# A change to a kernel

A Trainium2 kernel in Tile. Each change is traced through the code before it is run; then its result is given, and at the end why.

## The inputs

From the reference program:

~~~python
D_MODEL = 1024
BATCH = 1
SEQ = 512
DEPTH = 2
CHUNK = 64
Q_BLOCK = 128
RMS_EPS = 1e-6
ROPE_THETA = 500000.0
MLA_ROPE_THETA = 10000.0
MACARON_WEIGHT = 0.5
N_MOD = 9
D_FF = 2816
FOX_HEADS = 8
FOX_HD = 64
FOX_GATE_BIAS = 3.0
DSA_HEADS = 8
DSA_HD = 64
DSA_ROT = DSA_HD // 4
IDX_HEADS = 4
IDX_HD = 64
IDX_ROT = IDX_HD // 4
DSA_TOPK_MAX = 256
MLA_HEADS = 8
MLA_NOPE = 128
MLA_ROPE = 64
MLA_V = 128
MLA_Q_LORA = 384
MLA_KV_LORA = 256
MLA_DOWN = MLA_Q_LORA + MLA_KV_LORA + MLA_ROPE
HYB_SIZES = (FOX_HEADS * FOX_HD, FOX_HEADS * FOX_HD, FOX_HEADS * FOX_HD, FOX_HEADS,
             DSA_HEADS * DSA_HD, DSA_HEADS * DSA_HD, DSA_HEADS * DSA_HD,
             IDX_HEADS * IDX_HD, IDX_HEADS, IDX_HD)
HYB_IN = sum(HYB_SIZES)
HYB_OUT = FOX_HEADS * FOX_HD + DSA_HEADS * DSA_HD
N_EVEN = (DEPTH + 1) // 2
N_ODD = DEPTH // 2
DEPTH_2 = 1
ATTN_GROUPS = ((128, 1), (512, 4), (2048, 16))
N_ATTN_GROUPS = len(ATTN_GROUPS)
HEADS_PER_GROUP = 6
HEAD_DIM = 64
SSD_CONV = 4
def setup_inputs(seed=0):
    out = dict(first_inputs(seed))
    for name, value in second_inputs(seed + 1).items():
        if name != "x":
            out[name + "_2"] = value
    return out
def setup_inputs(seed=0):
    import zlib
    import numpy as np
    out = dict(_drawn_inputs(seed))
    spreads = {}
    factors = {'norm_g': 5.323,
     'fox_b_f': 3.7,
     'mla_q_norm': 8.0,
     'mla_kv_norm': 8.0,
     'rel_bias_2': 8.0,
     'ln1_g_2': 3.216,
     'b_gate_2': 8.0,
     'ssd_conv_b_2': 4.394,
     'ssd_norm_w_2': 6.08,
     'ln2_g_2': 4.465,
     'ffn_conv_b_2': 4.56,
     'final_g_2': 25.507,
     'ssd_d_2': 37.02}
    for name, (base, spread) in spreads.items():
        noise = np.random.default_rng([zlib.crc32(name.encode()), seed]).standard_normal(out[name].shape)
        drawn = base * np.exp(spread * noise) if base else spread * noise
        out[name] = __import__('jax').numpy.asarray(drawn.astype(out[name].dtype))
    for name, factor in factors.items():
        out[name] = (out[name] * factor).astype(out[name].dtype)
    return out
~~~

## The kernel

This version passes the check below. Parts that the changes do not touch are left out, as marked.

~~~python
import math
from contextlib import ExitStack
import numpy as np
import concourse.bass as bass
import concourse.tile as tile
from concourse import mybir
F32 = mybir.dt.float32
F32R = mybir.dt.float32r
BF16 = mybir.dt.bfloat16
I32 = mybir.dt.int32
AF = mybir.ActivationFunctionType
OP = mybir.AluOpType
# ... lines 13 to 15 left out
T = 512
D = 1024
# ... lines 18 to 224 left out
HALF = (slice(0, T // 2), slice(T // 2, T))
class Norm:
    def __init__(self, k, h, a, sh, inner, pool=None):
        self.k, self.h, self.a, self.sh, self.inner = k, h, a, sh, inner
        self.ssq = [k.big.tile([P, T], F32, name="ssq")]
        if inner:
            self.ssq.append(pool.tile([P, T], F32, name="ssq1"))
        self.rows = self.ssq
        self.last = [[] for _ in self.ssq]
        self.late = KD
        self.X = None
        self.state = {}
    def add(self, c, sl):
        nc = self.k.nc
        for i, ssq in enumerate(self.ssq):
            kw = {"scale": self.inner(c)} if i else {}
            if c == 0:
                nc.scalar.activation(ssq[:, sl], self.h[:, c, sl], AF.Square, **kw)
            else:
                q = self.k.t()
                nc.scalar.activation(q[:, sl], self.h[:, c, sl], AF.Square, **kw)
                if c >= self.late:
                    self.last[i].append(q)
                else:
                    nc.vector.tensor_tensor(ssq[:, sl], ssq[:, sl], q[:, sl], op=OP.add)
    def stats(self, j):
        k, nc = self.k, self.k.nc
        p = k.pq()
        n = len(self.ssq)
        for i, ssq in enumerate(self.ssq):
            k.colsum(p, 64 * i, [ssq] + self.last[i], HALF[j])
            self.last[i].clear()
        self.R = k.t()
        if n == 1:
            k.spread(self.R, k.rsqrt(k.by_token(p, 2, D), 2), 2)
            return
        vt = k.t()
        nc.vector.transpose(vt[:, :128], p[:, :128])
        both = k.s(4)
        nc.vector.tensor_scalar(both[:, 2:], vt[:, 0:64:32], 1.0 / D, EPS, op0=OP.mult, op1=OP.add)
        nc.vector.tensor_scalar(both[:, :2], vt[:, 64:128:32], 1.0 / D, None, op0=OP.mult)
        nc.vector.scalar_tensor_tensor(both[:, :2], both[:, 2:], EPS, both[:, :2], op0=OP.mult, op1=OP.add)
        k.spread(self.R, k.rsqrt(both, 4), 4)
    def row(self, j):
        k = self.k
        p = k.pq()
        for i, row in enumerate(self.rows):
            k.along(p, 256 * i, self.R, 64 * len(self.rows), 64 * i, 64)
            k.nc.scalar.activation(row[:, HALF[j]], p[:, 256 * i:256 * i + 256], AF.Copy)
    def u(self, sl, upto):
        k, nc = self.k, self.k.nc
        if self.X is None:
            self.X = k.new_x()
        us = self.state.setdefault(sl.start, {})
        def first(c):
            if c >= KD or c in us:
                return
            us[c] = u = k.t()
            nc.vector.scalar_tensor_tensor(u[:, sl], self.h[:, c, sl], self.a(c), self.rows[0][:, sl], op0=OP.mult, op1=OP.mult)
        for c in range(min(upto, KD - 1) + 1):
            if us.get(c, 0) is None:
                continue
            first(c)
            first(c + 1)
            hi, lo = self.X[0][:, c, sl], self.X[1][:, c, sl]
            k.hi_shifted(hi, us[c][:, sl], self.sh and self.sh(c))
            first(c + 2)
            k.lo_shifted(lo, us[c][:, sl], hi, self.sh and self.sh(c))
            us[c] = None
    def more(self):
        k, nc = self.k, self.k.nc
        for c in range(KD):
            q = k.t()
            nc.vector.tensor_tensor(q, self.h[:, c, :], self.rows[1], op=OP.mult)
            nc.scalar.activation(self.h[:, c, :], q, AF.Copy, scale=self.inner(c))
            yield TILE_NS / 4
class Lazy:
    def __init__(self, make):
        self.make, self.it = make, None
    def __call__(self):
        self.it = self.it or self.make()
        return self.it
    @property
    def X(self):
        return self.it.X
class Final(Norm):
# ... lines 311 to 323 stand in the diff
    def __init__(self, tc, dr, ctx):
        self.tc, self.nc, self.dr, self.ctx = tc, tc.nc, dr, ctx
        self.lin = {}
        self.order = []
        for l in linears():
            l.base = len(self.order)
            self.lin[l.name] = l
            self.order += [(l.name, j) for j in range(l.nt)]
        self.raw, self.spl = {}, {}
        self.loaded = self.high = self.split = self.low = 0
        self.sides = []
    def pool(self, name, bufs=1, space=None, ctx=None):
        kw = {} if space is None else {"space": space}
        return (ctx or self.ctx).enter_context(self.tc.tile_pool(name=name, bufs=bufs, **kw))
    def setup(self):
        nc = self.nc
        self.cst = self.pool("cst")
        self.wp = self.pool("wp", bufs=self.NRAW)
        self.wh = self.pool("wh", bufs=self.NSPL)
        self.big = self.pool("big")
        self.tmp = self.pool("tmp", bufs=6)
        self.tiny = self.pool("tiny", bufs=8)
        self.ps = self.pool("ps", bufs=3, space=PSUM)
        self.qs = self.pool("qs", bufs=5, space=PSUM)
        self.ctx.enter_context(self.tc.manual_schedule())
        self.vcol, n = {}, 0
        for name, (c, _) in vectors().items():
            self.vcol[name] = n
            n += c
        self.vec = self.cst.tile([P, n], F32, name="vec")
        nc.gpsimd.dma_start(self.vec, self.dr["vec"])
        self.ones = self.cst.tile([P, P], F32, name="ones")
        nc.vector.memset(self.ones, 1.0)
        self.ccol, n = {}, 0
        for name, x in constants().items():
            self.ccol[name] = (n, x.shape[1])
            n += x.shape[1]
        self.ident = self.const("ident")
        self.rope_c = self.const("rope")
        self.identb = self.const("ident", BF16)
        self.causal = self.const("causal", BF16)
        self.chunk = self.const("chunk", BF16)
        self.cst.tile([P, 8], F32, name="line")
    def const(self, name, dt=F32, pool=None):
        a, n = self.ccol[name]
        t = (pool or self.cst).tile([P, n], dt, name="c_" + name + str(dt)[-2:])
        self.nc.gpsimd.dma_start(t, self.dr["cst"][:, a:a + n])
        return t
    def v(self, name, c, n=1):
        o = self.vcol[name] + c
        return self.vec[:, o:o + n]
    def vc(self, name, off=0):
        return lambda c: self.v(name, off + c)
    def t(self, shape=(P, T), dt=F32):
        return self.tmp.tile(list(shape), dt, name="t")
    def s(self, n=1):
        return self.tiny.tile([P, n], F32, name=f"s{n}")
    def pm(self):
        return self.ps.tile([P, T], F32, name="pm")
    def pq(self):
        return self.qs.tile([P, T], F32, name="pq")
    def _load(self):
        g = self.loaded
        name, j = self.order[g]
        t = self.wp.tile([P, 8 * P], F32, name="wraw")
        self.nc.sync.dma_start(t, self.dr["w_" + name][j])
        self.raw[g] = t
        self.loaded += 1
    def _hi(self):
        g = self.high
        if self.loaded <= g:
            self._load()
        hi = self.wh.tile([P, 8 * P], F32R, name="whi")
        self.nc.scalar.activation(hi, self.raw[g], AF.Copy)
        self.spl[g] = (hi,)
        self.high += 1
    def _split(self):
        g = self.split
        if self.high <= g:
            self._hi()
# ... lines 404 to 483 left out
    def hi_lo(self, hi, lo, src):
        nc = self.nc
        nc.scalar.activation(hi, src, AF.Copy)
# ... lines 487 to 503 left out
    def rstd1(self, ssq, n):
        p = self.pq()
        self.colsum(p, 0, [ssq], slice(0, T))
        v = self.by_token(p, 4, n)
        R = self.t()
        self.spread(R, self.rsqrt(v, 4), 4)
        return R
    def rstd2(self, R):
        pb = self.pq()
        self.along(pb, 0, R, P, 0, P)
        return pb
    def colsum(self, p, at, xs, sl):
        w = (sl.stop - sl.start) // 4
        for i, x in enumerate(xs):
            for q in range(4):
                self.nc.tensor.matmul(p[32 * q:32 * q + 32, at:at + w], self.ones[:, :32],
                                      x[:, sl.start + q * w:sl.start + q * w + w],
# ... lines 521 to 527 left out
    def spread(self, R, r, m):
        d = self.ident.rearrange("p (q b) -> p q b", b=32)
        self.nc.vector.tensor_tensor(R[:, :128 * m].rearrange("p (q a b) -> p q a b", q=4, b=32),
                                     d[:, :, None, :].to_broadcast([P, 4, m, 32]),
                                     r[:, None, :, None].to_broadcast([P, 4, m, 32]), op=OP.mult)
    def along(self, pb, at, R, n, r0, w):
        self.nc.tensor.matmul(pb[:, at:at + 4 * w].rearrange("p (q b) -> p q b", b=w), self.ones,
                              R[:, :4 * n].rearrange("p (q b) -> p q b", b=n)[:, :, r0:r0 + w], start=True, stop=True)
# ... lines 536 to 548 left out
    def hi_shifted(self, hi, src, sh):
        if sh is None:
            self.nc.scalar.activation(hi, src, AF.Copy)
# ... lines 552 to 558 left out
    def scaled(self, n, src, r, a, dst):
# ... lines 560 to 565 left out
        for c in range(n):
# ... lines 567 to 569 left out
            nc.scalar.activation(hi, us[c], AF.Copy)
# ... lines 571 to 574 left out
    def bridge(self, tail, nm, head, lead=None, xs=None):
# ... lines 576 to 578 left out
        if lead:
            source, room, wait, split = lead
            out = [self.pm(), self.pm(), self.pm(), self.pq()]
# ... lines 582 to 617 left out
        def half(sl, c):
            po = self.pm()
            for i in range(nk):
                self.use(lin, (c if sl is HALF[1] else n0) * nk + (i if sl is HALF[1] else 0))
                self.mm3(po[:, sl], self.blk(lin, c * nk + i), (xs[i][0][:, sl], xs[i][1][:, sl]), i == 0, i == nk - 1)
# ... lines 623 to 625 left out
            resid(c, po, sl)
            nm.add(c, sl)
        A, B = HALF
        for c in range(n0, KD):
            half(A, c)
        todo += [[3000, lambda: nm.stats(0)], [6600, lambda: nm.row(0)],
# ... lines 632 to 635 left out
        if head is None:
            nm.stats(1)
            nm.row(1)
# ... lines 639 to 642 left out
        out = [self.pm(), self.pq(), self.pq(), self.pq()]
        nm.u(A, KD - 1)
        todo += [[2600, lambda: nm.stats(1)], [8000, lambda: nm.row(1)], [8000, lambda: nm.u(B, 1)]]
        for j, sl in enumerate(HALF):
            for k in range(KD):
# ... lines 648 to 652 left out
                for i in range(4):
                    self.use(hl, b0 + (4 * k + i if j else 0))
                    self.mm3(out[i][:, sl], self.blk(hl, b0 + 4 * k + i), (X[0][:, k, sl], X[1][:, k, sl]),
# ... lines 656 to 659 left out
    def swiglu(self, tag, X, h, gate, nm, head):
        nc = self.nc
        with ExitStack() as st:
            hp = self.pool("hid" + tag, ctx=st)
            def resid(c, po, sl):
                nc.vector.scalar_tensor_tensor(h[:, c, sl], po[:, sl], gate(c), h[:, c, sl], op0=OP.mult, op1=OP.add)
# ... lines 666 to 740 left out
    def begin(self):
# ... lines 742 to 762 left out
        row = self.rstd(nm.ssq[0], D)
        make(0)
        nc.scalar.activation(nm.rows[0], row, AF.Copy)
        out = [self.pq(), self.pq(), self.pq(), self.pm(), self.pm(), self.pm(), self.pq(), self.pq()]
        lin = self.lin["f00u0"]
        X = nm.X = self.new_x()
        for c in range(KD):
# ... lines 770 to 772 left out
            nc.vector.scalar_tensor_tensor(u, h[:, c, :], nm.a(c), nm.rows[0], op0=OP.mult, op1=OP.mult)
# ... lines 774 to 828 left out
    def softplus(self, out, x, t):
# ... lines 830 to 832 left out
        nc.scalar.activation(e, e, AF.Exp, scale=-1.0)
# ... lines 834 to 845 left out
    def attend(self, units, logits, peak, scale, value, width, done, ns, ready=lambda u: True):
# ... lines 847 to 849 left out
        for i in range(n + 2):
            while i < n and not ready(units[i][0]):
                yield ns
            if i < n:
                u, nk = units[i]
                for e in range(2):
                    L[i, e] = self.pq()
                logits(u, [L[i, 0], L[i, 1]], nk)
            if 0 <= i - 2 < n:
                u, nk = units[i - 2]
                po = self.pq()
# ... lines 861 to 873 left out
            if 0 <= i - 1 < n:
                u, nk = units[i - 1]
                for e in range(2):
                    pt = self.pq()
# ... lines 878 to 881 left out
                    nc.scalar.activation(PT[i - 1, e][:, :nk * P], pt[:, :nk * P], AF.Copy)
            if i < n:
# ... lines 884 to 889 left out
                nc.vector.tensor_scalar(m, m, -scale, None, op0=OP.mult)
                for e in range(2):
                    nc.scalar.activation(PP[i, e][:, :nk * P], src[e], AF.Exp, bias=m[:, e:e + 1], scale=scale,
# ... lines 893 to 895 left out
                for e in range(2):
                    p = PP[i, e][:, :nk * P]
                    nc.scalar.activation(p, p, AF.Copy, scale=l[:, e:e + 1])
            yield ns / 2
    def hybrid(self, X, h, gate, nm, head):
        nc = self.nc
        st = ExitStack()
        with st:
# ... lines 904 to 919 left out
            def keep(x, dst, c, p):
                t = dst[x, c] = cp.tile([P, T], F32, name=x + ("q" if dst is Q else "k"))
                if x == "f":
                    nc.scalar.activation(t, p, AF.Copy)
# ... lines 924 to 933 left out
            def values(x, c0):
                t = V[x] = mp.tile([P, 4, T], F32, name=x + "v")
                p = [self.pm(), self.pm(), self.pm(), self.pq()]
                yield from self.tokens(lin, _hyb_at(c0), X, range(KD), [(p[j], slice(j * P, j * P + P)) for j in range(4)], 4)
                for j in range(4):
                    nc.scalar.activation(t[:, j, :], p[j], AF.Copy)
# ... lines 940 to 975 left out
    def resid(self, h, gate):
        def add(c, po, sl):
            self.nc.vector.scalar_tensor_tensor(h[:, c, sl], po[:, sl], gate(c), h[:, c, sl], op0=OP.mult, op1=OP.add)
        return add
    def index(self, mp, misc, iq, ik, selb):
# ... lines 981 to 983 left out
        p = self.pq()
# ... lines 985 to 987 left out
        nc.scalar.activation(iwt, pv[:, :, 32:36], AF.Copy, scale=0.5 * 0.125)
        nc.scalar.activation(ff, pv[:, :, :8], AF.Copy, scale=-1.0)
# ... lines 990 to 992 left out
        for b in range(1, 4):
# ... lines 994 to 996 left out
            for hh in range(4):
                if hh % 2 == 0:
                    p2 = [self.pq(), self.pq()]
# ... lines 1000 to 1017 left out
    def fox(self, mp, misc, Q, K_, V, o, done_):
# ... lines 1019 to 1024 left out
        nc.scalar.activation(oh, ohc[:, :, None].to_broadcast([P, 8, P]), AF.Copy)
# ... lines 1026 to 1029 left out
        p = self.pq()
# ... lines 1031 to 1044 left out
        p = self.pq()
# ... lines 1046 to 1048 left out
        nc.scalar.activation(gb[:96], p[:96], AF.Copy)
# ... lines 1050 to 1061 left out
        def done(u, po):
            c, b = u
            nc.scalar.activation(o[:, c, b * P:b * P + P], po[:, :P], AF.Copy)
# ... lines 1065 to 1068 left out
    def dsa(self, Q, K_, V, o, selb, done_):
# ... lines 1070 to 1074 left out
        def peak(u, e, p, pp, mx, nk):
            n = nk * P
            nc.vector.tensor_tensor_reduce(pp[:, :n], p[:, :n], selb[u[1]][:, :n], op0=OP.add, op1=OP.max,
                                           scale=1.0, scalar=-3e38, accum_out=mx)
            return pp[:, :n]
        def done(u, po):
            c, b = u
            nc.scalar.activation(o[:, c, b * P:b * P + P], po[:, :P], AF.Copy)
# ... lines 1083 to 1086 left out
    def mla(self, X, h, gate, nm, head):
        nc = self.nc
        with ExitStack() as st:
# ... lines 1090 to 1099 left out
            def take(c, ssq):
                nc.scalar.activation(raw[:, c, :], p[c], AF.Copy)
# ... lines 1102 to 1111 left out
            p.append(self.pq())
# ... lines 1113 to 1124 left out
            def project():
                lin = self.lin["mg"]
                for g in range(4):
# ... lines 1128 to 1139 left out
                    for c in range(2):
                        nc.scalar.activation(vt[:, 2 * c:2 * c + 2, :].rearrange("p a b -> p (a b)"), p[c], AF.Copy)
                    for c in range(2):
                        p = self.pm()
                        yield from self.chain(lin, b0 + 4 + 2 * c, self.xk(xkv, (0, 1)), p)
                        nc.scalar.activation(kn[:, c, :], p, AF.Copy)
                    if g == 0:
                        self.rope(kr, rot, self.ROT16)
                    for c in range(3):
                        p = self.pm()
                        yield from self.chain(lin, b0 + 8 + 3 * c, self.xk(X, range(3)), p)
                        if c:
                            nc.scalar.activation(qn[:, c - 1, :], p, AF.Copy)
# ... lines 1153 to 1169 left out
            def done(u, po):
                g, b = u
                done_units[0] += 1
                nc.scalar.activation(o[:, 2 * g:2 * g + 2, b * P:b * P + P],
                                     po[:, :2 * P].rearrange("p (a b) -> p a b", b=P), AF.Copy)
# ... lines 1175 to 1187 left out
    def second(self, X, h, more, nm, head):
# ... lines 1189 to 1195 left out
        rows = self.skew
        xs = self.xk(X, range(KD))
        def gate(j, c, p):
            g = self.t()
            nc.scalar.activation(g, p, AF.Tanh, bias=self.hbg[:, j * 8 + c:j * 8 + c + 1], scale=0.5)
# ... lines 1201 to 1207 left out
        with ExitStack() as st:
# ... lines 1209 to 1240 left out
            for c in range(KD):
# ... lines 1242 to 1246 left out
                nc.scalar.activation(raw(c), p0, AF.Copy)
# ... lines 1248 to 1255 left out
            for c in range(13):
# ... lines 1257 to 1267 left out
                nc.scalar.activation(x, p0, AF.Identity, bias=self.v("conv_b", i), scale=w(3))
# ... lines 1269 to 1277 left out
                if c in XB_POOL:
# ... lines 1279 to 1282 left out
                    for n in range(2):
# ... lines 1284 to 1287 left out
                        nc.scalar.activation(out[n], p0, AF.Copy, scale=self.v("pool_scale", 2 * g + n))
# ... lines 1289 to 1335 left out
        with ExitStack() as st:
# ... lines 1337 to 1343 left out
            p = [self.pm(), self.pm(), self.pm(), self.pq()]
            yield from self.tokens(lin, 0, X, range(KD), [(p[t][:, :384], slice(t * P, t * P + P)) for t in range(4)], 3)
            for t in range(4):
                nc.scalar.activation(v0[:, t, :], p[t][:, :384], AF.Copy)
            att = None
            for g in range(3):
                lin = self.lin[f"at{g}"]
                toep = self.toeplitz(rows, g, gp)
# ... lines 1352 to 1357 left out
                for c in range(2):
                    nc.scalar.activation(vn[:, 2 * c:2 * c + 2, :].rearrange("p a b -> p (a b)"), p[c], AF.Copy)
                for b in range(4):
                    nc.sync.dma_start(vb[32 * b:32 * b + 32], vn[:, b, :])
                for c in range(6):
                    p0 = self.pm()
                    yield from self.chain(lin, 16 + 8 * c, xs, p0)
                    if c % 3 == 0:
                        nc.scalar.activation(qk[:, c, :], p0, AF.Copy)
                    else:
                        nc.scalar.activation(qk[:, c, :].rearrange("p (r i) -> p r i", r=4),
                                             p0.rearrange("p (i r) -> p r i", r=4), AF.Copy)
# ... lines 1370 to 1376 left out
            for what, c in GA_ORDER:
                p0 = self.pm()
                if what == "g":
# ... lines 1380 to 1382 left out
                    nc.scalar.activation(gs[-1], p0, AF.Tanh, bias=self.hbg[:, c:c + 1], scale=0.5)
                else:
# ... lines 1385 to 1389 left out
                    if c < 4:
                        made.append([pp.tile([P, T], F32R, name="x") for _ in range(2)])
                        nc.scalar.activation(made[c][0], mg[:, c, :], AF.Copy)
# ... lines 1393 to 1402 left out
            def resid(c, po, sl):
                h = mg[:, c, sl]
                nc.vector.scalar_tensor_tensor(h, po[:, sl], 0.5, h, op0=OP.mult, op1=OP.add)
            yield from self.bridge((lin, KD, resid, 4), n, head, (lambda k: mg[:, k, :], None, None, back), made)
    def ssd(self, sp, sp2, xb, dtx):
# ... lines 1408 to 1415 left out
        p = self.pq()
# ... lines 1417 to 1420 left out
        nc.scalar.activation(x, p[:, :80], AF.Copy)
# ... lines 1422 to 1429 left out
        p = self.pq()
        nc.tensor.matmul(p[:, :64], tri, ad, start=True, stop=True)
        nc.tensor.matmul(p[:, 64:128], one, ad, start=True, stop=True)
        nc.scalar.activation(acs, p[:, :64], AF.Copy)
# ... lines 1434 to 1437 left out
        p = self.pq()
        nc.tensor.transpose(p[:64, :P], acs, self.ident)
        line = sp2.tile([P, P], F32, name="line")
        nc.scalar.activation(line[:64], p[:64, :P], AF.Copy)
        rows = self.dram.tile([64, P], F32, name="acs")
        nc.gpsimd.dma_start(rows, line[:64])
# ... lines 1444 to 1448 left out
        def fetch(c, g, half):
            E = sp2.tile([P, 4, P], F32, name="E")
            nc.gpsimd.dma_start(E, bass.AP(tensor=rows.tensor, offset=rows.offset + (16 * c + 8 * g + 4 * half) * P,
                                           ap=[[0, P], [P, 4], [1, P]]))
            return E
        def finish(c, g, half, E, O, xd, xe, cb, py):
# ... lines 1455 to 1468 left out
            if half and c < 3:
                pt = self.pq()
# ... lines 1471 to 1479 left out
        for n, (c, g, half) in enumerate(steps):
            s = slice(c * P, c * P + P)
            E = nxt
            if half == 0:
                py = self.pq()
                px = self.pq()
                for i in range(4):
                    nc.tensor.transpose(px[:, i * P:i * P + P], xb[:, 4 + 4 * g + i, s], self.ident)
                pb = self.pq()
# ... lines 1489 to 1501 left out
            if half == 0:
                cb = sp2.tile([P, 2 * P], F32, name="cb")
                nc.vector.tensor_tensor(cb[:, :P], pb[:, :P], tri, op=OP.mult)
                if c < 3:
                    nc.scalar.activation(cb[:, P:], pb[:, P:2 * P], AF.Copy)
# ... lines 1507 to 1522 left out
    def toeplitz_rows(self):
# ... lines 1524 to 1526 left out
        rows = self.dram.tile([6, n], F32, name="relrow")
        skew = self.skew = self.dram.tile([6, P, n], F32, name="skew")
        with ExitStack() as st:
# ... lines 1530 to 1535 left out
            row = ap.tile([P, n], F32, name="relrow")
            yield 4 * TILE_NS
            for j, (a, w) in enumerate(((0, RA), (RA, RB), (RA + RB, RB))):
                p = self.pq()
                nc.tensor.matmul(p[:6, :w], tab[:, 6 * j:6 * j + 6], rel[:, a:a + w], start=True, stop=True)
                nc.scalar.activation(row[:6, a:a + w], p[:6, :w], AF.Copy, scale=8.0)
                yield TILE_NS
            nc.gpsimd.dma_start(rows, row[:6])
        nc.gpsimd.dma_start(skew, bass.AP(tensor=rows.tensor, offset=rows.offset, ap=[[n, 6], [0, P], [1, n]]))
    def toeplitz(self, rows, g, gp):
# ... lines 1546 to 1548 left out
        for e in range(2):
            j = 2 * g + e
            t = gp.tile([P, 512], F32, name=f"toep{e}")
            at = rows.offset + j * P * n + P - 1
            nc.gpsimd.dma_start(t[:, :256], bass.AP(tensor=rows.tensor, offset=at, ap=[[n - 1, P], [1, 256]]))
            nc.gpsimd.dma_start(t[:, 256:].rearrange("p (a b) -> p a b", b=P),
                                bass.AP(tensor=rows.tensor, offset=at + RA, ap=[[n - 1, P], [RB, 2], [1, P]]))
            out.append(t)
        return out
    def dilated(self, g, gp, pool, toep, qk, v0, vb, hi, lo):
        nc = self.nc
        R = [slice(0, 64), slice(64, 128)]
        def values(part, b, js, y):
            for j in js:
                for e in range(2):
# ... lines 1564 to 1567 left out
                    nc.tensor.matmul(po[part][R[e], b * P:b * P + P], v, y[:, e, j, :], start=j == js.start, stop=j == 1,
# ... lines 1569 to 1571 left out
        for part in range(2):
            for b in range(4):
                p = [self.pq(), self.pq()]
# ... lines 1575 to 1578 left out
                for e in range(2) if part == 0 else ():
                    nc.tensor.matmul(p[e][:, c0:256], qk[R[e], 0, t], qk[R[e], 3, (b - 1) * P + c0:(b + 1) * P],
                                     start=True, stop=True)
                for j in range(2) if part == 1 else ():
                    for e in range(2):
                        nc.tensor.matmul(p[e][:, j * P:j * P + P], qk[R[e], 1 + j, t], qk[R[e], 4 + j, t],
                                         start=True, stop=True)
                m, l = ML[:, part, b, 0, :], ML[:, part, b, 1, :]
                for e in range(2):
                    nc.vector.tensor_tensor_reduce(x[:, e, c0:], p[e][:, c0:256], toep[e][:, part * 256 + c0:part * 256 + 256],
                                                   op0=OP.add, op1=OP.max, scale=1.0, scalar=-3e38, accum_out=m[:, e:e + 1])
                nc.vector.tensor_scalar(m, m, -0.125, None, op0=OP.mult)
                for e in range(2):
                    nc.scalar.activation(x[:, e, c0:], x[:, e, c0:], AF.Exp, bias=m[:, e:e + 1], scale=0.125,
# ... lines 1593 to 1617 left out
        po = [self.pq(), self.pq()]
        last = None
        for part in range(2):
            for b in range(4):
# ... lines 1622 to 1625 left out
                pt = self.pq()
# ... lines 1627 to 1634 left out
                nc.scalar.activation(y[:, :, js.start:, :], ptv[:, :, js.start:, :], AF.Copy)
# ... lines 1636 to 1641 left out
        nc.scalar.activation(oa, po[0], AF.Copy)
# ... lines 1643 to 1645 left out
    def conv_ffn(self, X, h, nm):
        nc = self.nc
        with ExitStack() as st:
            hp = self.pool("hidc", ctx=st)
            cp = self.pool("conv", bufs=2, ctx=st)
            for half in range(2):
# ... lines 1652 to 1654 left out
                def conv(c, p):
                    y = cp.tile([P, T], F32, name="cv")
                    w = lambda k: self.v("fconv_w", k * 44 + c)
                    nc.scalar.activation(y, p, AF.Identity, bias=self.v("fconv_b", c), scale=w(2))
# ... lines 1659 to 1680 left out
                def resid(c, po, sl):
                    nc.vector.tensor_tensor(h[:, c, sl], h[:, c, sl], po[:, sl], op=OP.add)
# ... lines 1683 to 1760 left out
~~~

## The check

Each version is built for the chip and then run in the instruction-level simulator with its race detector on. The run must end, and the outputs must be finite and agree with the reference within bounds. A version can fail by a data race, a semaphore race, a deadlock, NaN or inf, wrong values, a read of memory that it has not written, or a refusal by the build. The simulator fills memory that was never written with NaN and refuses most reads of bytes that still belong to an earlier tile. Tile gives a tile its slot at its first write; tiles of one tag take their slots in the order in which the code first writes them, while other ready work may be reordered; a deadlock over slots is found when the kernel is built.

## Change 1, to the kernel above

~~~diff
--- before.py
+++ after.py
@@ -311,13 +311,22 @@
     def __init__(self, k, h, a, out):
         super().__init__(k, h, a, None, None)
         self.out = out
+    def row(self, j):
+        k = self.k
+        self.p = k.pq()
+        k.along(self.p, 0, self.R, 64, 0, 64)
+        k.nc.scalar.activation(self.rows[0][:, HALF[j]], self.p[:, :256], AF.Copy)
     def more(self, j):
         k, nc = self.k, self.k.nc
         sl = HALF[j]
         for c in range(KD):
             u = k.t()
-            nc.vector.scalar_tensor_tensor(u[:, sl], self.h[:, c, sl], self.a(c), self.rows[0][:, sl], op0=OP.mult, op1=OP.mult)
-            nc.sync.dma_start(self.out[:, c, sl], u[:, sl])
+            if c in (2, 5):
+                nc.gpsimd.scalar_tensor_tensor(u[:, sl], self.h[:, c, sl], self.a(c), self.rows[0][:, sl], op0=OP.mult, op1=OP.mult)
+                nc.gpsimd.dma_start(self.out[:, c, sl], u[:, sl])
+            else:
+                nc.vector.scalar_tensor_tensor(u[:, sl], self.h[:, c, sl], self.a(c), self.p[:, :256], op0=OP.mult, op1=OP.mult)
+                (nc.sync if c % 2 == 0 else nc.scalar).dma_start(self.out[:, c, sl], u[:, sl])
 class K:
     quad = None
     NRAW, NSPL, AHEAD = 3, 5, 5
~~~

### Trace

1. The diff in order.
 - Hunk a: `Final` gains `row(self, j)`. It takes a `pq` tile (tag `pq`, pool `qs`, 5 bufs, PSUM [P,512] F32 = one bank), keeps it as `self.p`, fills columns 0:256 through `along`, and copies them by ScalarE to `self.rows[0][:, HALF[j]]`.
 - Hunk b: in `more(j)`, for c = 2 and 5 the product moves to GpSimd with the SBUF operands `h`, `a(c)`, `rows[0]`, and the store moves to the GpSimd queue.
 - Hunk c: for c = 0, 1, 3, 4, 6, 7 VectorE reads `self.p[:, :256]` in place of `rows[0][:, sl]`.
 - Hunk d: those stores go to sync for c = 0, 4, 6 and to scalar for c = 1, 3, 7.
 - Tags touched: `pq`, `t` (6 bufs of 2 KiB per partition). No tag or pool grows, so no space sum is needed.

2. Does the override compute what the base `row` did? `Final` calls `super().__init__(k, h, a, None, None)`, so `inner` is None, `self.ssq` has one entry and `len(self.rows)` is 1. The base loop for i = 0 gives `k.along(p, 0, self.R, 64, 0, 64)` and a copy of `p[:, 0:256]`. The override passes at = 0, n = 64, r0 = 0, w = 64: identical. Inside `along`, the output is `pb[:, 0:256]` viewed as q=4, b=64; the moving operand is `R[:, :256]` viewed the same way and sliced 0:64, so 4 x 64 on both sides. `stats` with n == 1 calls `k.spread(self.R, ..., 2)`, which writes `R[:, :256]`. All 256 columns read were written. The matmul has `start=True, stop=True`, so the columns are overwritten and not added to. It closes there.

3. Are the columns of `self.p` the right ones for `sl`? For j = 0, `sl` is 0:256 and column i of p is token i. For j = 1, `sl` is 256:512, and p column i was copied to `rows[0][:, 256 + i]`, so token 256 + i. `u[:, sl]` and `h[:, c, sl]` are 256 wide, as is `p[:, :256]`. The shapes agree, and both sources hold the same F32 numbers; a Copy without scale changes nothing that would matter at the bounds.

4. Is the VectorE form legal? Inputs: `h[:, c, sl]` in SBUF, pointer scalar `a(c)` in SBUF, `self.p[:, :256]` in PSUM; output `u` in SBUF. The Trainium skill's PSUM page allows at most one tensor input from PSUM per VectorE instruction, and pointer scalars do not count. There is exactly one here, F32 at offset 0. All operands start at partition 0, so quadrants agree. Legal.

5. Does anything on GpSimd touch PSUM? For c = 2 and 5 the operands are `u` (pool `tmp`), `h`, the `vec` column, and `rows[0]`, which is `ssq` from pool `big`. All are SBUF. This is why the copy to `rows[0]` is kept: it supplies the two GpSimd trips. Who writes these bytes? `nc.scalar.activation(self.rows[0][:, HALF[j]], ...)` in the same `row(j)`, a tracked write that the GpSimd read must wait for.
 Does GpSimd have `scalar_tensor_tensor`? The skill names `TENSOR_TENSOR`, copy and memset for this engine and does not say about this two-op form. The printed lines do not show it used on GpSimd elsewhere. This remains a residual risk of refusal, with nothing printed that supports a refusal. Arithmetic would be F32 multiply twice, the same function.

6. Bank conflicts: `self.p` is written by TensorE, then read by ScalarE (the copy) and VectorE (c = 0, 1, ...). Two reads from different engines of one bank at once are a collision by the hardware rule. Here the tile is a tracked tile, and same-bank accesses by two engines within a tensor are serialized by the framework: the ScalarE copy is traced before the VectorE reads, and these wait for it. Other live tiles lie in other banks: ps 3 + qs 5 = 8 banks, one each. No unordered access is left.

7. Lifetime of `self.p`. It is a name overwritten by the next `row`. Question: can `row(1)` run before `more(0)`, so that half 0 would be scaled with half 1's statistics? Printed order in `bridge`: `todo += [[3000, lambda: nm.stats(0)], [6600, lambda: nm.row(0)],` and then, with `head is None`, `nm.stats(1)` and `nm.row(1)`. The places where `more(0)` and `more(1)` are called are left out (632 to 635 and 639 to 642). The list after `row(0)` goes on into the left-out lines with a further entry, and `more` takes j and works on one half. `self.R` has the same single-name structure: `stats(1)` replaces it, so `row(0)` must already be drained before `stats(1)`. That does not by itself place `more(0)`. With `rows[0]` the old code tolerated either order; the new one needs `more(0)` before `row(1)`. The printed lines fit that order but do not prove it.

8. Does holding the bank block slots? Suppose `row(0)`, `more(0)`, the second half, `stats(1)`, `row(1)`, `more(1)`. After `row(0)` takes one of 5 `qs` slots, the next `pq` tiles are those of `stats(1)` and `row(1)`: three tiles over 5 slots. `half` takes `self.pm()`, the other pool. The slot of p(0) is released after VectorE's c = 7 read, which depends on `h`, `a` and the `t` slots. No VectorE read of p waits for a later `pq` tile. No cycle is found.

9. The `t` ring. First trips: u0 (VectorE, sync), u1 (VectorE, scalar), u2 (GpSimd, gpsimd), u3 (VectorE, scalar), u4 (VectorE, sync), u5 (GpSimd, gpsimd). u6 reuses the slot of u0 and waits for its store to finish; u7 waits for u1's store on the ScalarE queue. That store waits for the VectorE product u1, issued earlier. The ScalarE `dma_start` for c = 7 waits for VectorE u7, which waits for store u1, earlier in the ScalarE queue. Every wait points backward in the traced order, so in-order queues cannot lock. Other `t` users such as `q` in `add` join the same ring with the same backward waits.

10. Same-queue order of store after product. On GpSimd, the product for c = 2 is spread over eight Q7 cores, and a following DMA is not ordered by issue. The read of `u` by `nc.gpsimd.dma_start` is a tracked dependency on the product, so it waits for its completion semaphore. Sync and scalar stores wait on VectorE likewise. DMA kinds: F32 to F32 if the output is as before, no cast, no transpose, so all three queues are permitted. Each c and half writes a disjoint region `self.out[:, c, sl]`, so order between the queues does not matter.

11. Reuse of `rows[0]` = `ssq`: `row(1)` writes columns 256:512 while GpSimd may still read 0:256; disjoint. The WAR of `row(j)` against `colsum` reading `ssq` half j is tracked, and is also carried by data: the row derives from that sum. Columns 0:256 are not written again.

12. Weighing. Operand legality, shapes, PSUM ordering, slots and semaphores close. Two points stay open on unseen facts: the call order of `more(0)` against `row(1)` (would give wrong values), and acceptance of the GpSimd two-op form (would be a refusal). Neither is shown to fail by a printed line. The riskiest new access is VectorE's read of `self.p[:, :256]`; it is closed by `k.along(self.p, 0, self.R, 64, 0, 64)` in the same half's `row`, provided that half's `more` follows directly. The forecast is a pass.

Verdict before the run: it passes the check (chance of passing: 77 in 100).

### Result

The version was refused by the build.

~~~text
ValueError: I-24281: Engine Pool is invalid for TensorScalarPtr instruction. Must be DVE. A scalar_tensor_tensor runs only on the Vector engine (DVE), and the compiler refuses the program. Use nc.vector.scalar_tensor_tensor
  line 634, in half: tick(327)
  line 623, in tick: todo.pop(0)[1]()
  line 641, in <lambda>: [6600, (lambda: nm.more(0)) if head is None else (lambda: nm.u(A, 1))]]
  line 325, in more: nc.gpsimd.scalar_tensor_tensor(u[:, sl], self.h[:, c, sl], self.a(c), self.rows[0][:, sl], op0=OP.mult, op1=OP.mult)
~~~

## Trying a fix

The build refuses line 325 of `more`: `nc.gpsimd.scalar_tensor_tensor` becomes a TensorScalarPtr instruction, for which engine Pool is invalid; it must be DVE. Step 5 left this as an open risk. The call runs as `nm.more(0)` from `tick(327)` inside `half`; c = 0 and 1 take the VectorE branch, and c = 2 is the first trip onto Pool. The change moved the form there, and c = 5 shares the line. A repair must supply `h * a(c) * rows[0]` without that form on Pool. Returning it to VectorE would undo the offload. A Pool `tensor_tensor` keeps the two-tensor product, and a ScalarE Copy with `scale=self.a(c)` finishes it, as `Norm.more` already does with `inner(c)`.

~~~diff
--- before.py
+++ after.py
@@ -323,5 +323,6 @@
             u = k.t()
             if c in (2, 5):
-                nc.gpsimd.scalar_tensor_tensor(u[:, sl], self.h[:, c, sl], self.a(c), self.rows[0][:, sl], op0=OP.mult, op1=OP.mult)
+                nc.gpsimd.tensor_tensor(u[:, sl], self.h[:, c, sl], self.rows[0][:, sl], op=OP.mult)
+                nc.scalar.activation(u[:, sl], u[:, sl], AF.Copy, scale=self.a(c))
                 nc.gpsimd.dma_start(self.out[:, c, sl], u[:, sl])
             else:
~~~

Pool now gets a plain two-input product over SBUF operands, and ScalarE scales `u` in place before the Pool store. Tile tracks both dependencies; no slot is added, and every new wait points backward. Only the rounding order changes. The message shows `more(0)` in the list after `row(0)`; whether it is always drained before `row(1)` replaces `self.p` rests on left-out lines. That is the main remaining risk, and a pass is likely. Chance of passing: 86 in 100.

The patched version passed the check.

The run confirms that the refused call was the only thing stopping this version, and that `tensor_tensor` on Pool with the ScalarE scaling agrees with the reference; the patched version was not run on a chip. The patch cures the fault by removing the refused form from Pool. It gives up a part of the change: for c = 2 and 5 the factor `a(c)` moves to ScalarE, and the Pool store waits for it.

## Why change 1 failed

The rule that decides the case comes from the build's message: a `scalar_tensor_tensor` is a Vector engine instruction. Having all operands in SBUF does not make it legal on GpSimd. Before the change these lines were protected because `more` issued the form on `nc.vector` for all c. The Trainium skill's GPSIMD page names the plain two-input form, which the patched version uses.

On a chip. The build refuses this version, so no program exists and nothing reaches a chip.

The trace in hindsight. Step 5 went wrong. It asked "Does GpSimd have `scalar_tensor_tensor`?" and answered with "a residual risk of refusal, with nothing printed that supports a refusal". Absence of a rule was taken as leave. In the printed kernel every `scalar_tensor_tensor` is issued on `nc.vector`, and the diff moves one to another engine for the first time; that should have led the forecast.

Step 7 left the order of `more(0)` against `row(1)` open. The message shows `more(0)` as a todo entry used when `head is None`, and `row(1)` stands in the printed `if head is None:` block; whether the list is drained between them stands in left-out lines. The patched version keeps `self.p` and passed, so no such fault appeared there.

Step 12 listed the refusal as open and still let the pass stand. It also called VectorE's read of `self.p[:, :256]` the riskiest new access, while the patched version keeps that read and the GpSimd instruction was the one refused. Steps 2 to 4 hold.

To carry over. When a change moves an instruction to another engine, check that this exact instruction form exists there, not just that its operands are reachable: `scalar_tensor_tensor` is refused on GpSimd, while the patch's plain `tensor_tensor` with `op=OP.mult` on F32 SBUF operands is accepted.
